# A change to a kernel

A Trainium2 kernel in Tile. Each change is traced through the code before it is run; then its result is given, and at the end why.

## The inputs

From the reference program:

~~~python
D_MODEL = 1024
BATCH = 1
SEQ = 2048
DEPTH = 1
DEC_BATCH = 8
DEC_SEQ = 8
PAST_LEN = 16384
PAGE_SIZE = 128
N_MIXERS = 4
NH = 4
GROUP_WIDTH = D_MODEL // N_MIXERS
HEAD_DIM = GROUP_WIDTH // NH
MIX_WIDTH = N_MIXERS * GROUP_WIDTH
D_FF = 4 * D_MODEL
EPS = 1e-6
RWKV_R_W = 32
RWKV_R_A = 32
RWKV_R_G = 64
RWKV_GN_EPS = 64e-5
GLA_R = 16
GLA_CHUNK = 16
GLA_GATE_NORM = 16.0
DN_CONV = 4
DN_CHUNK = 64
SSM_STATE = 128
SSM_GROUPS = 2
SSM_CONV = 4
SSM_CHUNK = 64
SSM_XBC = GROUP_WIDTH + 2 * SSM_GROUPS * SSM_STATE
RWKV_SIZES = (GROUP_WIDTH, GROUP_WIDTH, GROUP_WIDTH, RWKV_R_W, RWKV_R_A, RWKV_R_G)
GLA_SIZES = (GROUP_WIDTH, GROUP_WIDTH, GROUP_WIDTH, GROUP_WIDTH, GLA_R)
DN_SIZES = (3 * GROUP_WIDTH, GROUP_WIDTH, NH, NH)
SSM_SIZES = (GROUP_WIDTH, SSM_XBC, NH)
RWKV_COLS = sum(RWKV_SIZES)
GLA_COLS = sum(GLA_SIZES)
DN_COLS = sum(DN_SIZES)
SSM_COLS = sum(SSM_SIZES)
IN_SIZES = (RWKV_COLS, GLA_COLS, DN_COLS, SSM_COLS)
P_TOTAL = sum(IN_SIZES)
F32 = jnp.float32
~~~

The reference program's inputs, by name, type and shape:

~~~text
x_prompt: float32 [1, 2048, 1024]
x_sample: float32 [8, 8, 1024]
state_rwkv_shift: float32 [1, 8, 896]
state_rwkv_wkv: float32 [1, 8, 4, 64, 64]
state_gla: float32 [1, 8, 4, 64, 64]
state_dn_conv: float32 [1, 8, 3, 768]
state_dn: float32 [1, 8, 4, 64, 64]
state_ssm_conv: float32 [1, 8, 3, 768]
state_ssm: float32 [1, 8, 4, 64, 128]
c_prompt: float32 [1, 1024]
c_sample: float32 [8, 1024]
ada_w: float32 [1, 1024, 6144]
ada_b: float32 [1, 6144]
norm1_w: float32 [1, 1024]
norm2_w: float32 [1, 1024]
w_in: float32 [1, 1024, 3996]
w_out: float32 [1, 1024, 1024]
w_up: float32 [1, 1024, 4096]
w_down: float32 [1, 4096, 1024]
rwkv_mu: float32 [1, 896]
rwkv_w0: float32 [1, 256]
rwkv_w2: float32 [1, 32, 256]
rwkv_a0: float32 [1, 256]
rwkv_a2: float32 [1, 32, 256]
rwkv_g2: float32 [1, 64, 256]
rwkv_k_k: float32 [1, 256]
rwkv_k_a: float32 [1, 256]
rwkv_r_k: float32 [1, 256]
rwkv_ln_w: float32 [1, 256]
rwkv_ln_b: float32 [1, 256]
gla_gk_w2: float32 [1, 16, 256]
gla_gk_b: float32 [1, 256]
gla_norm_w: float32 [1, 256]
dn_conv_w: float32 [1, 4, 768]
dn_A_log: float32 [1, 4]
dn_dt_bias: float32 [1, 4]
dn_norm_w: float32 [1, 256]
ssm_conv_w: float32 [1, 4, 768]
ssm_conv_b: float32 [1, 768]
ssm_dt_bias: float32 [1, 4]
ssm_A_log: float32 [1, 4]
ssm_D: float32 [1, 4]
ssm_norm_w: float32 [1, 256]
final_norm_w: float32 [1024]
~~~

## The kernel

This version passes the check below. Parts that the changes do not touch are left out, as marked.

~~~python
import math
from contextlib import ExitStack
import numpy as np
import concourse.bass as bass
import concourse.tile as tile
from concourse import mybir
F32 = mybir.dt.float32
F32R = mybir.dt.float32r
U8 = mybir.dt.uint8
AF = mybir.ActivationFunctionType
ALU = mybir.AluOpType
AX = mybir.AxisListType
D = 1024
KT = 8
T_P = 2048
T_S = 64
NT = T_P + T_S
# ... lines 18 to 24 left out
WR, WH, WL = 4, 3, 3
A_SLOTS = [[("a0", "a1") if (i > 0) == (q > 0) else ("a2", "a3") for q in range(len(p))] for i, p in enumerate(A_PASSES)]
PCOLS = {"ada_b": 0, "norm1": 48, "norm2": 56, "final": 64}
NPP = 72
class Dense:
    def __init__(self, es, tc, io):
        self.tc, self.nc, self.io = tc, tc.nc, io
        nc = self.nc
        self.const = es.enter_context(tc.tile_pool(name="const", bufs=1))
        self.wp = es.enter_context(tc.tile_pool(name="wpool", bufs=1))
# ... lines 35 to 41 stand in the diff
        self.ident = c.tile([128, 128], F32, name="ident")
        nc.sync.dma_start(self.ident, io["c_ident"])
        self.ones = c.tile([128, 128], F32, name="ones")
        nc.vector.memset(self.ones, 1.0)
        self.pp = c.tile([128, NPP], F32, name="pp")
        nc.sync.dma_start(self.pp, io["pp"])
        self.biases = {}
        self.x2 = self.dram.tile([128, KT, NT], F32, name="x2d")
    def phase(self, pool, width, temps=4, xs=6, lo_eng=None):
        self.sb, self.W, self.temps, self.xs = pool, width, temps, xs
        self.lo_eng = lo_eng or [self.nc.vector]
    def n(self, p):
        self.uid += 1
        return f"{p}_{self.uid}"
    def bias(self, v):
        if v not in self.biases:
            t = self.const.tile([128, 1], F32, name=f"bias{len(self.biases)}")
# ... lines 59 to 64 left out
    def psum(self, tag="d"):
        if self.aux is None:
            return self.ps.tile([128, 512], F32, tag="d", name=self.n("psd"))
        pool, bufs = (self.ps, DPS) if tag == "d" else (self.aux, dict(t=AUX_T, e=5 - AUX_T)[tag])
        return pool.tile([128, 512], F32, tag=tag, name=self.n("ps" + tag), bufs=bufs)
    def d2(self, tag="d2", bufs=None):
        return self.sb.tile([128, self.W], F32, tag=tag, name=self.n(tag), bufs=bufs or self.temps)
    def act(self, tags, w, bufs=1):
        return [self.sb.tile([128, KT, w], F32R, tag=tag, name=self.n(tag), bufs=bufs) for tag in tags]
    def wload(self, src):
        nc, out = self.nc, []
        for h in range(2):
            raw = self.wp.tile([128, 512], F32, tag="wr", name=self.n("wr"), bufs=WR)
            hi = self.wp.tile([128, 512], F32R, tag="wh", name=self.n("wh"), bufs=WH)
            lo = self.wp.tile([128, 512], F32R, tag="wl", name=self.n("wl"), bufs=WL)
            self.w_dma = nc.sync.dma_start(raw, src[:, h * 512 : h * 512 + 512]).ins.name
            nc.scalar.copy(hi, raw)
            self.lo_i += 1
            self.lo_eng[self.lo_i % len(self.lo_eng)].tensor_tensor(out=lo, in0=raw, in1=hi.bitcast(F32), op=ALU.subtract)
            out.append((hi, lo))
        return out
    def after_w(self, dma):
        self.tc.add_manual_dep(dma.ins, self.w_dma, mybir.DependencyInfo(mybir.DependencyClass.NoSync, mybir.DependencyReason.SCHED_ONLY),
                               reason="weights first")
    def mm3(self, ps, w, ks, first=True, last=True, **kw):
        nc = self.nc
        whi, wlo = w
        for i, (xh, xl) in enumerate(ks):
# ... lines 93 to 96 left out
    def project(self, src, xs, tag="d"):
        w = self.wload(src)
        out = [self.psum(tag)[:, :n] for n, _, _ in xs]
        for h in range(2):
            for ps, (n, hi, lo) in zip(out, xs):
                self.mm3(ps, w[h], [(hi[:, k], lo[:, k]) for k in range(4 * h, 4 * h + 4)], h == 0, h == 1)
        return out
    def ada(self, raw, halves, psum, tmp):
        nc, c = self.nc, self.const
        self.ada_raw, self.ada_halves, self.ada_psum, self.ada_tiles = raw, halves, psum, []
        cT = tmp[:, 0:256].rearrange("p (k b) -> p k b", b=32)
# ... lines 108 to 110 left out
        sg = tmp[:, 256:328].rearrange("p (k b) -> p k b", b=9)
# ... lines 112 to 115 left out
        self.fold4 = tmp[:, 328:337]
# ... lines 117 to 119 left out
        self.mod = c.tile([128, 48, 9], F32, name="mod")
# ... lines 121 to 125 left out
    def ada_part(self, i):
        nc = self.nc
        g, k = (1, 0, 2, 3, 4, 5)[i // 8], i % 8
        raw = self.ada_raw()
        for h in range(2):
            d = nc.sync.dma_start(raw[h], self.io["ada_w"][g, k][:, h * 512 : h * 512 + 512])
            if self.w_dma:
                self.after_w(d)
        self.ada_tiles.append(raw)
# ... lines 135 to 137 left out
        ps = [self.ada_psum() for _ in range(2)]
        for k, w in enumerate(self.ada_tiles):
# ... lines 140 to 148 left out
        nc.vector.tensor_tensor(out=self.mod[:, g * 8 : g * 8 + 8], in0=pt[:, 0:72].rearrange("p (j b) -> p j b", b=9),
                                in1=self.P("ada_b", g * 8, 8).unsqueeze(2).to_broadcast([128, 8, 9]), op=ALU.add)
    def ada_fold(self, A, name, base):
        nc = self.nc
        nc.vector.tensor_scalar(out=A, in0=self.mod[:, base : base + 8, :], scalar1=1.0, scalar2=None, op0=ALU.add)
        w = self.P(name, 0, 8).unsqueeze(2).to_broadcast([128, 8, 9])
        nc.vector.tensor_tensor(out=A, in0=A, in1=w, op=ALU.mult)
    def rstd_bc(self, s, n):
# ... lines 157 to 165 left out
        for p, j0, j1 in ((bw, 0, full), (n % bw, full, nb)):
            if p and j1 > j0:
                nc.scalar.activation(c[:p, j0:j1], ps[:p, j0:j1], AF.Identity, scale=1.0 / D, bias=self.bias(EPS)[:p])
# ... lines 169 to 173 left out
        r = self.d2("rstd", 2)
        nc.scalar.copy(r[:, :n], ps[:, :n])
        return r
    def pow(self, ap, ex, p0=0):
        e = self.bias(ex)[p0 : p0 + ap.shape[0]]
        self.nc.gpsimd.tensor_tensor(out=ap, in0=ap, in1=e.to_broadcast(list(ap.shape)), op=ALU.pow)
# ... lines 180 to 185 left out
    def sumsq(self, s, x, first):
# ... lines 187 to 189 left out
        else:
            q = self.d2()[:, : x.shape[1]]
# ... lines 192 to 197 left out
    def modulate(self, src, r, A, shb, t0, n, hi, lo):
        nc = self.nc
        ns = self.split_cols(t0, n)
        for k in range(KT):
            x = self.xload(src, k, t0, n)
            t = self.d2()
            nc.vector.scalar_tensor_tensor(out=t[:, ns:n], in0=x[:, ns:n], scalar=A[:, k, 0:1], in1=r[:, ns:n],
                                           op0=ALU.mult, op1=ALU.mult)
            sh = self.mod[:, shb + k, 0:1]
            if self.mod_eng() is nc.gpsimd:
                nc.scalar.activation(t[:, ns:n], t[:, ns:n], AF.Identity, bias=sh)
                nc.scalar.copy(hi[:, k, ns:n], t[:, ns:n])
                nc.gpsimd.tensor_tensor(out=lo[:, k, ns:n], in0=t[:, ns:n], in1=hi[:, k, ns:n].bitcast(F32), op=ALU.subtract)
            else:
                nc.scalar.activation(hi[:, k, ns:n], t[:, ns:n], AF.Identity, bias=sh)
                nc.vector.scalar_tensor_tensor(out=lo[:, k, ns:n], in0=t[:, ns:n], scalar=sh,
                                               in1=hi[:, k, ns:n].bitcast(F32), op0=ALU.add, op1=ALU.subtract)
            if ns:
                xs = x[:, :ns]
                nc.vector.tensor_tensor(out=xs, in0=xs, in1=r[:, :ns], op=ALU.mult)
                nc.vector.tensor_tensor(out=self.b8(xs), in0=self.b8(xs), in1=self.m8(A[:, k, 1:9]), op=ALU.mult)
                nc.vector.tensor_tensor(out=self.b8(xs), in0=self.b8(xs), in1=self.m8(self.mod[:, shb + k, 1:9]), op=ALU.add)
                nc.scalar.copy(hi[:, k, :ns], xs)
                nc.vector.tensor_tensor(out=lo[:, k, :ns], in0=xs, in1=hi[:, k, :ns].bitcast(F32), op=ALU.subtract)
    def hold(self, tile):
        self.held = []
        for k in range(KT):
            self.held.append(tile(k))
            self.xget(self.held[k], self.io["xT"], k, *A_PASSES[0][0])
    def xget(self, t, src, k, t0, n):
        self.nc.sync.dma_start(t[:, :n], src[:, k, t0 : t0 + n])
    def xload(self, src, k, t0, n):
        if t0 == 0 and self.held is not None:
            return self.held[k]
        t = self.d2("xp", self.xs) if self.xalloc is None else self.xalloc()
        self.xget(t, src, k, t0, n)
        return t
    def stage_A(self, i, store, between):
        nc = self.nc
        acts = []
        for q, (t0, n) in enumerate(A_PASSES[i]):
# ... lines 239 to 243 left out
            self.held = None
        for j, ct in enumerate([31] + list(range(31))):
# ... lines 246 to 248 left out
            for (t0, n, _, _), ps in zip(acts, self.project(self.io["w_in"][ct], [(n, hi, lo) for _, n, hi, lo in acts])):
                o = self.d2("uo", 2)
                nc.scalar.copy(o[:, :n], ps)
                store(ct, t0, n, o)
    def norm_A(self, t0, n):
        s = self.d2("ssum", 2)
        for k in range(KT):
            self.sumsq(s[:, :n], self.xload(self.io["xT"], k, t0, n)[:, :n], k == 0)
        self.a_rstd[t0, n] = self.rstd_bc(s, n)
    def gated_add(self, dst, ps, base, ct, ns, n):
        nc = self.nc
        nc.vector.scalar_tensor_tensor(out=dst[:, ns:n], in0=ps[:, ns:n], scalar=self.mod[:, base + ct, 0:1], in1=dst[:, ns:n],
                                       op0=ALU.mult, op1=ALU.add)
        if ns:
# ... lines 263 to 279 stand in the diff
                    h = hi[:, q * 4 : q * 4 + 4, j : j + m]
                    nc.scalar.copy(h, p3)
                    nc.vector.tensor_tensor(out=lo[:, q * 4 : q * 4 + 4, j : j + m], in0=p3, in1=h.bitcast(F32), op=ALU.subtract)
            s = self.d2("ssum", 2) if salloc is None else salloc()
            for ct in range(KT):
                ps, = self.project(self.io["w_out"][ct], [(n, hi, lo)], "e")
                x = self.xload(self.io["xT"], ct, t0, n)
                self.gated_add(x, ps, 16, ct, self.split_cols(t0, n), n)
                nc.sync.dma_start(self.x2[:, ct, t0 : t0 + n], x[:, :n])
                self.sumsq(s[:, :n], x[:, :n], ct == 0)
            rs.append((s, n))
        return rs
    def F_mod(self, bi, rs, htags, hbufs=1):
        hs = []
        for (t0, n), r in zip(F_BLOCKS[bi], [self.rstd_bc(s[:, :n], n) for s, n in rs]):
            hi, lo = self.act(htags, n, hbufs)
            self.modulate(self.x2, r, self.A2, 24, t0, n, hi, lo)
            hs.append((n, hi, lo))
        return hs
    def split(self, hi, lo, x):
        nc = self.nc
# ... lines 301 to 342 stand in the diff
            hi = self.wp.tile([128, 512], F32R, tag="wh", name=self.n("wh"), bufs=WH)[:, :wide]
            lo = self.wp.tile([128, 512], F32R, tag="wl", name=self.n("wl"), bufs=WL)[:, :wide]
            self.split(hi, lo, x)
            return hi, lo
        yield parts(a11)
# ... lines 348 to 354 stand in the diff
        yield parts(s1)
        yield parts(a22)
        yield parts(s4)
    def quad(self, srcs, wide, blocks, read):
        ps = {}
        for i, w in enumerate(self.forms_w(srcs, wide)):
            bank, first = (0, 1, 0, 1, 2, 1, 2)[i], i in (0, 1, 4)
            for b, n, xs in blocks:
                if first:
                    ps[b, bank] = self.psum("de"[b])[:, :n]
                p = ps[b, bank]
                hi, lo = xs[i]
                self.mm3(p, w, [(hi[:, k], lo[:, k]) for k in range(wide // 128)], first, True, skip_group_check=True)
                read(b, i, p)
    def up_quad(self, pair, blocks, tmp, out):
        nc = self.nc
        held = {}
        def read(b, i, p):
            n = p.shape[1]
            t = lambda tag: tmp(b, tag)[:, :n]
            if i == 0:
                s = held[b, "s"] = t("s")
                nc.scalar.copy(s, p)
                return
            if i in (1, 3):
                u = held[b, i] = t("u" if i == 1 else "v")
                nc.vector.tensor_tensor(out=u, in0=p, in1=held[b, "s"], op=ALU.add)
                return
            r = t("r")
            if i == 2:
                nc.scalar.activation(r, p, AF.Relu)
            else:
                nc.vector.tensor_tensor(out=r, in0=p, in1=held[b, {4: 3, 5: "s", 6: 1}[i]], op=ALU.add)
                nc.scalar.activation(r, r, AF.Relu)
            nc.scalar.activation(r, r, AF.Square)
            row, col = {2: (0, 0), 4: (1, 1), 5: (1, 0), 6: (0, 1)}[i]
            out(2 * pair + row, 2 * b + col, r)
        self.quad([self.io["w_up"][2 * pair + i] for i in range(2)], 512, blocks, read)
    def F_up(self, bi, hs, ftile, cc):
        nc = self.nc
        tiles = F_BLOCKS[bi]
        b0 = tiles[0][0]
        f = []
        for j in range(4):
            fh, fl = ftile(j)
            for (t0, n), ps in zip(tiles, self.project(self.io["w_up"][cc * 4 + j], hs)):
                o = t0 - b0
                r = self.d2()
# ... lines 403 to 405 left out
                nc.vector.tensor_tensor(out=fl[:, o : o + n], in0=r[:, :n], in1=fh[:, o : o + n].bitcast(F32), op=ALU.subtract)
            f.append((fh, fl))
        return f
    def hidden(self, f_d, cc, take, raws, parts):
        f = []
        for j in range(4):
            raw = take(raws)
            self.nc.sync.dma_start(raw.bitcast(F32), f_d[cc * 4 + j])
            hi, lo = take(parts), take(parts)
            self.split(hi, lo, raw.bitcast(F32))
            f.append((hi, lo))
        return f
    def F_down2(self, tiles, f, acc, cc):
        for c2 in range(4):
            w = self.wload(self.io["w_down"][cc, c2])
            for ci in range(2):
                ct = c2 * 2 + ci
                for i, (o, n) in enumerate(tiles):
# ... lines 424 to 426 left out
    def F_end2(self, acc, t0, o, n):
        nc = self.nc
        s = self.d2("ssum", 2)
# ... lines 430 to 441 left out
    def F_down(self, bi, f, acc, cc, one=None):
        tiles = F_BLOCKS[bi]
        b0 = tiles[0][0]
        for c2 in range(4):
            w = self.wload(self.io["w_down"][cc, c2])
            for ci in range(2):
                ct = c2 * 2 + ci
                for t0, n in tiles if one is None else [one]:
# ... lines 450 to 453 left out
    def F_acc(self, bi, acc):
        tiles = F_BLOCKS[bi]
        b0, n_all = tiles[0][0], sum(n for _, n in tiles)
        self.nc.sync.dma_start(acc, self.x2[:, :, b0 : b0 + n_all])
    def F_end(self, bi, acc, one=None):
        nc = self.nc
        tiles = F_BLOCKS[bi]
        b0 = tiles[0][0]
        for t0, n in tiles if one is None else [one]:
            o = t0 - b0
            s = self.d2("ssum", 2)
# ... lines 465 to 478 left out
S = 256
# ... lines 480 to 485 left out
BUFS = {"t1": 7, "u1": 2, "t2": 5, "u2": 2, "m1": 3, "m2": 2}
# ... lines 487 to 497 left out
    def tile(self, shape, dt, tag, name, bufs=1):
        tag = self.tag(tag)
        return self.pool.tile(shape, dt, tag=tag, name=name, bufs=BUFS.get(tag, bufs))
class Mix:
    def __init__(self, K, es, pcols, const):
        self.K, self.tc, self.nc, self.io = K, K.tc, K.nc, K.io
        nc = self.nc
        self.pc = pcols
        self.sb = Slots(es.enter_context(self.tc.tile_pool(name="mix", bufs=1)))
        self.ps = es.enter_context(self.tc.tile_pool(name="mps", bufs=1, space=bass.MemoryType.PSUM))
        self.const = c = const
# ... lines 509 to 516 left out
    def n(self, p):
        return self.K.n(p)
# ... lines 519 to 525 left out
        return self.sb.tile([128, w], F32, tag=tag, name=self.n(tag), bufs=bufs)
    def f2(self, tag):
        return self.sb.tile([128, 512], F32, tag=tag, name=self.n(tag), bufs=1)
# ... lines 529 to 531 left out
        return self.sb.tile([128, 1024], F32, tag=tag, name=self.n(nm or tag), bufs=1)
    def v3(self, ap, b):
        return ap.rearrange("p (a b) -> p a b", b=b)
    def solve(self, NB, tag, blk=32, merge=True):
# ... lines 536 to 542 left out
        tmp = self.sb.tile([128, 8, 32], F32, tag="Xt", name=self.n("Xt"), bufs=1)
        nc.vector.tensor_copy(X, self.v3(self.x0, 32))
        for j in range(31, 0, -1):
# ... lines 546 to 550 left out
            nc.vector.tensor_tensor(out=tmp[:, :n, :w], in0=X[:, a:hi, j : j + 1].to_broadcast([128, n, w]),
                                    in1=MM[:, j, lo:j].unsqueeze(1).to_broadcast([128, n, w]), op=ALU.mult)
            nc.vector.tensor_tensor(out=X[:, a:hi, lo:j], in0=X[:, a:hi, lo:j], in1=tmp[:, :n, :w], op=ALU.add)
# ... lines 554 to 580 left out
    def init(self):
        nc, c = self.nc, self.const
        for t, src in ((self.mp, self.io["mp"]), (self.mk, self.io["c_masks"]), (self.lw, self.io["lw"]), (self.nb, self.io["nb"][:, 0:2]),
                       (self.x0, self.io["c_x0"])):
            nc.sync.dma_start(t, src)
# ... lines 586 to 614 left out
    def log1p_of(self, eng, p, e):
        eng.tensor_scalar(out=p, in0=e, scalar1=LOG1P[-1], scalar2=None, op0=ALU.mult)
        for co in LOG1P[-2::-1]:
            eng.scalar_tensor_tensor(out=p, in0=p, scalar=co, in1=e, op0=ALU.add, op1=ALU.mult)
    def log1p_wide(self, p, e):
# ... lines 620 to 622 left out
        add = lambda o, a, b: nc.gpsimd.tensor_tensor(out=o, in0=a, in1=b, op=ALU.add)
        e2, c = t(), t()
        pair = lambda o, i: nc.scalar.activation(o, e, AF.Identity, scale=LOG1P[i + 1], bias=self.K.bias(LOG1P[i]))
# ... lines 626 to 641 left out
    def gates(self, od):
# ... lines 643 to 670 left out
        for tt in range(2):
# ... lines 672 to 675 left out
            pl = self.psum()
            nc.tensor.matmul(pl, lhsT=self.m_seg, rhs=r.rearrange("p k h i -> p (k h i)"), start=True, stop=True)
            Lt = L[:, tt].rearrange("p k x -> p (k x)")
            nc.scalar.activation(Lt, pl, AF.Exp)
# ... lines 680 to 700 left out
    def conv_silu(self, uload, ct, hi, wb, bias, t0, outs):
# ... lines 702 to 710 left out
        for q in range(2):
            w = lambda i: self.cw[:, wb + q * 4 + i : wb + q * 4 + i + 1]
            if bias is None:
                nc.scalar.activation(y[:, q], uv[:, q, 3:], AF.Copy, scale=w(3))
            else:
                nc.scalar.activation(y[:, q], uv[:, q, 3:], AF.Identity, scale=w(3), bias=self.cw[:, bias + q : bias + q + 1])
# ... lines 717 to 737 left out
    def gdn(self, uload, yout, t0, od=None, gt=None):
# ... lines 739 to 753 left out
        for i, src in enumerate((qT, kT)):
            sq = self.t()[:, :512].rearrange("p (a b) -> p a b", b=256)
            nc.scalar.activation(sq, src, AF.Square)
# ... lines 757 to 772 left out
        for src, dst, sc in ((kT, kN, gt["el"][:, 0].rearrange("p t h -> p (t h)")), (vT, vN, invs)):
            ps = self.psum()
            for tt in range(2):
                for pr in range(2):
                    x = tt * 256 + pr * 128
                    nc.tensor.transpose(ps[:, x : x + 128], src[:, pr, tt * 128 : tt * 128 + 128], self.K.ident)
# ... lines 779 to 783 left out
        for p, (qo, ko) in enumerate(((0, 64), (192, 128))):
# ... lines 785 to 789 left out
        for hh in range(2):
            hr = 64 * hh
            ps = self.psum()
            for tt in range(2):
                for pr in range(2):
                    x = (tt * 2 + pr) * 128
                    for j, src in enumerate((kT, qT)):
                        for p in range(2):
# ... lines 798 to 800 left out
                            nc.tensor.matmul(ps[b : b + 64, x + j * 64 : x + j * 64 + 64], lhsT=kT[hr : hr + 64, pr, ck : ck + 64],
                                             rhs=src[hr : hr + 64, pr, cq : cq + 64], start=True, stop=True)
            pv = ps.rearrange("p (t r j x) -> p t r j x", t=2, r=2, j=2)
            Lv = L[:, :, 0].rearrange("p t (r h x) -> p t r h x", r=2, h=2)[:, :, :, hh]
            qs = slice(hh * 4, hh * 4 + 4)
# ... lines 806 to 813 left out
        for c in range(4):
# ... lines 815 to 820 left out
            nc.vector.tensor_tensor(out=R[b : b + 64], in0=vN[b : b + 64, tt], in1=ru[b : b + 64, 0:256], op=ALU.subtract)
# ... lines 822 to 847 left out
    def head_norm(self, yN, R, nt, d, sc, eps, eps_ap, wi, z):
# ... lines 849 to 856 left out
        if eps_ap is None:
# ... lines 858 to 863 left out
        if z is not None:
            nc.gpsimd.tensor_tensor(out=yN, in0=yN, in1=z, op=ALU.mult)
    def ssd(self, uload, yout, t0, od=None, gt=None):
# ... lines 867 to 911 left out
        py = self.psum()
# ... lines 913 to 942 left out
    def gla(self, uload, yout, t0, od=None, gt=None):
# ... lines 944 to 949 left out
        for pr in range(2):
# ... lines 951 to 1091 left out
        nc.vector.tensor_scalar(out=h[:, 2:4], in0=P("a0", 0, 2), scalar1=0.5, scalar2=None, op0=ALU.mult)
# ... lines 1093 to 1096 left out
        for pr in range(2):
# ... lines 1098 to 1125 left out
    def rwkv_lora(self, L, n):
# ... lines 1127 to 1131 left out
        for j, o in ((0, 0), (1, 32)):
            ps = self.psum()
            th = self.t()
            for pr in range(2):
                nc.tensor.matmul(ps[:, pr * n : pr * n + n], lhsT=self.lw[o : o + 32, pr * 128 : pr * 128 + 128], rhs=L[o : o + 32, :n],
                                 start=True, stop=True)
                nc.scalar.activation(th[:, pr * n : pr * n + n], ps[:, pr * n : pr * n + n], AF.Tanh, scale=0.5,
                                     bias=self.r_h[:, 2 * j + pr : 2 * j + pr + 1])
            out.append(th)
        return out
    def rwkv(self, uload, yout, t0, od=None, gt=None):
# ... lines 1143 to 1150 left out
        nc.scalar.activation(lw, lw, AF.Identity, scale=e05, bias=self.K.bias(e05))
# ... lines 1152 to 1177 left out
        for pr in range(2):
# ... lines 1179 to 1210 left out
        def second(tl):
# ... lines 1212 to 1231 left out
        for pr in range(2):
# ... lines 1233 to 1262 left out
        self.gn_fold(128, 2, [(slice(0, 64), VP[0:64, :, 0]), (slice(64, 128), VP[64:128, :, 1])], bonus, gN, gc)
# ... lines 1264 to 1310 left out
    def group_norm(self, yN, R, nt, gN, c, src=None, sq=None):
# ... lines 1312 to 1315 left out
        y0 = y4 if src is None else self.v3(src, 64)
        sq = (self.t() if sq is None else sq)[0:R, : nt * 256].rearrange("p (a b) -> p a b", b=64)
# ... lines 1318 to 1321 left out
        nc.vector.tensor_tensor(out=y4, in0=y0, in1=b8(st[:, 0:g]), op=ALU.subtract)
# ... lines 1323 to 1329 left out
    def sample_init(self):
        nc, c = self.nc, self.const
# ... lines 1332 to 1341 left out
    def s_inter(self, st, act, slots):
# ... lines 1343 to 1345 left out
        for pr in range(2):
            for b in range(8):
                for hh in range(2):
                    hs = slice(64 * hh, 64 * hh + 64)
# ... lines 1350 to 1354 left out
    def s_expand(self, src, rows):
        nr = rows.stop - rows.start
        x = self.t()[:, :512].rearrange("p (a b) -> p a b", b=64)
        self.nc.gpsimd.tensor_tensor(out=x[rows], in0=src.unsqueeze(1).to_broadcast([nr, 8, 64]),
# ... lines 1359 to 1362 left out
    def rwkv_s(self, uload):
# ... lines 1364 to 1399 left out
        for pr in range(2):
            nc.tensor.transpose(ps[0:64, pr * 128 : pr * 128 + 128], v[:, pr], self.K.ident)
        nc.scalar.copy(VP[0:64], ps[0:64, 0:256])
        t2 = lambda: self.t()[:, :128].rearrange("p (a b) -> p a b", b=n)
        kh, sq, k2, rk = t2(), t2(), t2(), t2()
        thv = self.v3(tha[:, :128], n)
        for pr in range(2):
# ... lines 1407 to 1413 left out
        for pr in range(2):
# ... lines 1415 to 1428 left out
        for pr in range(2):
# ... lines 1430 to 1440 left out
        for hh in range(2):
            hs = slice(64 * hh, 64 * hh + 64)
# ... lines 1443 to 1446 left out
            qs = slice(hh * 2, hh * 2 + 2)
# ... lines 1448 to 1453 left out
        for pr in range(2):
# ... lines 1455 to 1461 left out
        for pr in range(2):
# ... lines 1463 to 1477 left out
        for pr in range(2):
            py = self.psum()
            for hh in range(2):
                hd = pr * 2 + hh
                vx = self.s_expand(VP[:, hd * 64 : hd * 64 + 64], slice(0, 128))
# ... lines 1483 to 1488 left out
        self.gn_fold(64, 1, [(slice(0, 64), VP[0:64].unsqueeze(1))], ns[0:64, 0:4], gN[0:64, 0:1], gc)
        self.group_norm(yN, 64, 1, gN[0:64, 0:1], gc)
        self.s_yout(yN, 0)
    def gates_s(self, od):
# ... lines 1493 to 1515 left out
        pl = self.psum()
        nc.tensor.matmul(pl, lhsT=self.m8_seg, rhs=r.rearrange("p k i -> p (k i)"), start=True, stop=True)
        Lf = L.rearrange("p k x -> p (k x)")
        nc.scalar.activation(Lf, pl, AF.Exp)
# ... lines 1520 to 1534 left out
        for pr in range(2):
# ... lines 1536 to 1540 left out
    def conv_silu_s(self, uload, ct, hi, wb, bias, init):
# ... lines 1542 to 1545 left out
        for q in range(2):
# ... lines 1547 to 1550 left out
            if bias is None:
                nc.scalar.activation(yq, uv[:, q, :, 3:], AF.Copy, scale=w(3))
            else:
                nc.scalar.activation(yq, uv[:, q, :, 3:], AF.Identity, scale=w(3), bias=self.cw[:, bias + q : bias + q + 1])
# ... lines 1555 to 1570 left out
    def gdn_s(self, uload, gt):
# ... lines 1572 to 1586 left out
        s1, s2 = self.v3(sq[:, 0:128], 64), self.v3(sq[:, 128:384], 128)
        nc.scalar.activation(s1, qT, AF.Square)
        nc.scalar.activation(s2, kT, AF.Square)
        for pr in range(2):
            nc.tensor.matmul(sm[0:64, pr * 2 : pr * 2 + 2], lhsT=s1[:, pr], rhs=self.hm, start=True, stop=True)
            nc.tensor.matmul(sm[:, 4 + pr * 2 : 6 + pr * 2], lhsT=s2[:, pr], rhs=self.hm, start=True, stop=True)
# ... lines 1593 to 1603 left out
        for src, dst, sc in ((kT, kN, gt["el"][:, 0]), (vT, vN, invs)):
            ps = self.psum()
            for pr in range(2):
                nc.tensor.transpose(ps[:, pr * 128 : pr * 128 + 128], src[:, pr], self.K.ident)
# ... lines 1608 to 1615 left out
        for hh in range(2):
            hs = slice(64 * hh, 64 * hh + 64)
            ps = self.psum()
            for pr in range(2):
                for j, src in enumerate((kT[hs, pr, 0:64], qT[hs, pr])):
                    x = pr * 128 + j * 64
                    nc.tensor.matmul(ps[64:128, x : x + 64], lhsT=kT[hs, pr, 0:64], rhs=src, start=True, stop=True)
            pv = ps[64:128, 0:256].rearrange("p (r j x) -> p r j x", r=2, j=2)
            Lv = gt["L"][64:128, 0].rearrange("p (r h x) -> p r h x", r=2, h=2)[:, :, hh]
            qs = slice(hh * 2, hh * 2 + 2)
# ... lines 1626 to 1634 left out
        for pr in range(2):
# ... lines 1636 to 1638 left out
        nc.vector.tensor_tensor(out=R[64:128], in0=vN[64:128], in1=ru[64:128, 0:256], op=ALU.subtract)
# ... lines 1640 to 1651 left out
        self.s_update(S0, lambda hd: kN[64:128, hd * 64 : hd * 64 + 64], lambda hd: w[64:128, hd * 64 : hd * 64 + 64], slice(64, 128),
# ... lines 1653 to 1658 left out
        for pr in range(2):
# ... lines 1660 to 1668 left out
    def ssd_s(self, uload, gt):
# ... lines 1670 to 1678 left out
        R = slice(0, 64)
# ... lines 1680 to 1682 left out
        for pr in range(2):
            nc.tensor.transpose(ps[R, pr * 128 : pr * 128 + 128], xT[:, pr], self.K.ident)
            nc.tensor.transpose(ps[R, 256 + pr * 128 : 384 + pr * 128], BT[:, pr], self.K.ident)
        t1, t2 = self.t(), self.t()
        xD, xdt, xde, BN = t1[R, 0:256], t1[R, 256:512], t2[R, 0:256], t2[R, 256:512]
# ... lines 1688 to 1698 left out
        for i, tag in enumerate(("KQ", "MM")):
# ... lines 1700 to 1709 left out
        py = self.psum()
# ... lines 1711 to 1720 left out
        for i, Z0 in enumerate(Zh):
            zv = Z0.rearrange("p b h d -> p (b h) d")
            nc.gpsimd.tensor_tensor(out=zv, in0=zv, in1=el[:, 16 * i : 16 * i + 16].unsqueeze(2).to_broadcast([128, 16, 64]), op=ALU.mult)
        for hd in range(4):
# ... lines 1725 to 1727 left out
            for i, Z0 in enumerate(Zh):
                nc.vector.tensor_tensor(out=Z0[:, :, hd], in0=Z0[:, :, hd], in1=self.v3(ps[:, 256 * i : 256 * i + 256], 64), op=ALU.add)
        for i, Z0 in enumerate(Zh):
# ... lines 1731 to 1735 left out
    def gla_s(self, uload, od):
# ... lines 1737 to 1742 left out
        for pr in range(2):
            pz = ps[:, pr * 64 : pr * 64 + 64]
            nc.tensor.matmul(pz, lhsT=self.gw[:, pr * 128 : pr * 128 + 128], rhs=od[0:16, 0:64], start=True, stop=True)
            nc.scalar.activation(az[:, pr], pz, AF.Abs, bias=self.P("gk_b", pr))
# ... lines 1747 to 1749 left out
        nc.vector.tensor_tensor(out=zm, in0=zm, in1=l, op=ALU.subtract)
        b8 = v2()
        self.cumsum(fl(b8), fl(zm), 8)
        q, k, v = (self.t("u", 3)[:, :128].rearrange("p (a b) -> p a b", b=64) for _ in range(3))
        for i, x in enumerate((q, k, v)):
            for j in range(2):
                uload(x[:, j].rearrange("p (b x) -> p b x", x=8), TG + 2 * i + j)
        R = slice(0, 64)
        ps = self.psum()
        for pr in range(2):
# ... lines 1760 to 1762 left out
        l8 = self.K.bias(-math.log(8.0))
        q1, k1, k7, E = v2(), v2(), v2(), v2()
        i16 = 1.0 / 16
        nc.scalar.activation(E, b8, AF.Exp, scale=i16, bias=l8)
# ... lines 1767 to 1773 left out
        nc.vector.tensor_tensor(out=g8(E), in0=last.to_broadcast([128, 16, 8]), in1=g8(b8), op=ALU.subtract)
# ... lines 1775 to 1780 left out
        for hh in range(2):
            hs = slice(64 * hh, 64 * hh + 64)
# ... lines 1783 to 1787 left out
        for pr in range(2):
# ... lines 1789 to 1794 left out
        for pr in range(2):
# ... lines 1796 to 1806 left out
        self.s_yout(yN, 1)
MC = [("mu", 7), ("w0", 2), ("a0", 2), ("k_k", 2), ("k_a", 2), ("r_k", 2), ("gk_b", 2), ("dn_cw", 24), ("ssm_cw", 24), ("ssm_cb", 6)]
def mcols():
    o, d = 0, {}
    for n, w in MC:
        d[n] = o
        o += w
    d["_n"] = o
    return d
# ... lines 1816 to 1824 stand in the diff
class Lanes:
    def __init__(self, tc):
        self.tc, self.cur = tc, None
        self.at = {"1": 0, "2": 0, "dense": 1000000}
    def level(self):
        self.at["1"] = self.at["2"] = max(self.at["1"], self.at["2"])
    def use(self, lane):
        if self.cur:
            self.at[self.cur] = self.tc.cur_priority
        self.cur = lane
        self.tc.cur_priority = self.at[lane]
def build(tc, io):
    nc = tc.nc
    with ExitStack() as es:
        lo = [nc.gpsimd, nc.vector]
        lanes = Lanes(tc)
        lanes.use("dense")
        K = Dense(es, tc, io)
        tiles = [tn for p in A_PASSES for tn in p]
        u_d = [[K.dram.tile([128, n], F32, name=f"u{ct}_{i}") for i, (_, n) in enumerate(tiles)] for ct in range(32)]
        y_d = [K.dram.tile([S if b < 8 else T_S, D], F32, name=f"yd{b}") for b in range(9)]
        def store(ct, t0, n, o):
            i = [t for t, _ in tiles].index(t0)
# ... lines 1848 to 1852 left out
        def pieces(t0, n):
            for i, (a, w) in enumerate(tiles):
                lo, hi = max(t0, a), min(t0 + n, a + w)
                if lo < hi:
                    yield i, lo - a, lo - t0, hi - lo
        def uload(dst, ct, t0, n, rows=128):
            for i, a, o, w in pieces(T_S + t0, n):
                nc.sync.dma_start(dst[:, o : o + w], u_d[ct][i][0:rows, a : a + w])
        def uload_s(dst, ct):
            (i, a, _, w), = pieces(0, T_S)
            nc.sync.dma_start(dst, u_d[ct][i][:, a : a + w].rearrange("p (b x) -> p b x", x=8))
# ... lines 1864 to 1875 stand in the diff
        K.phase(p1s, AW, 3, 3, lo)
        M = Mix(K, pm, mcols(), p1s)
        tags = [("r", t) for t in ("AR", "KB", "KBn", "VP", "G2")] + [("d", t) for t in ("L", "KQ", "MM")]
        turn, more = [0], []
        def ada_halves():
            M.sb.who("r")
            return [M.t(w=520)[:, 0:512] for _ in range(2)]
        def ada_raw():
            i = turn[0]
            turn[0] += 1
            if 8 <= i < 14:
                if not more:
                    a = p1s.tile([128, 2, 1024], F32, tag="a3 a0 a1".split()[(i - 8) // 2], name=K.n("ada"), bufs=1)
                    more.extend([a[:, 1], a[:, 0]])
                raw = more.pop()
            else:
                who, tag = tags[i % len(tags)]
                M.sb.who(who)
                raw = M.p4(tag, "ada")
            return [raw[:, 0:512], raw[:, 512:1024]]
# ... lines 1896 to 1904 left out
        def sample():
            M.sb.who("d")
            od = M.sb.tile([48, 256], F32, tag="od", name="od_s", bufs=1)
            (j, a, _, w), = pieces(0, T_S)
# ... lines 1909 to 1915 left out
        M.yout_s = lambda m, yN: nc.sync.dma_start(y_d[8][:, m * 256 : m * 256 + 256], yN[0:T_S, 0])
        done, first = 0, {}
        for i in range(len(A_PASSES)):
            def between(j):
                if i == 0:
                    K.ada_part(16 + j)
                if i == len(A_PASSES) - 1 and j == OUT_AT:
                    first["rs"] = K.F_out(0, yload, ("a0", "a1"))
                if i == len(A_PASSES) - 1 and j == MOD_AT:
                    first["hs"] = K.F_mod(0, first["rs"], ("a0", "a1"))
# ... lines 1926 to 1930 left out
            end = sum(n for p in A_PASSES[: i + 1] for _, n in p) - T_S
# ... lines 1932 to 1950 left out
        pl = es.enter_context(tc.tile_pool(name="left", bufs=1, side="left", reuse_waits="tile"))
        hs = first["hs"]
        for bi in range(SMALL):
            final = bi == SMALL - 1
            n = F_BLOCKS[bi][0][1]
            acc = p1s.tile([128, KT, n], F32, tag="a2", name=K.n("acc"), bufs=1)
            f0 = p1s.tile([128, 2, 4, n], F32R, tag="a3", name=K.n("f"), bufs=1)
            K.F_acc(bi, acc)
            for cc in range(8):
                f = K.F_up(bi, hs, lambda j: (f0[:, 0, j], f0[:, 1, j]), cc)
                if cc == 7:
                    rs = K.F_out(bi + 1, yload, ("a0", "a1"))
                    if final:
                        rs2 = K.F_out(bi + 2, yload, ("a0", "a1"), slice(0, 1), salloc=lambda: pl.tile([128, BIG], F32, tag="ssum", name=K.n("ssum"), bufs=2))
                K.F_down(bi, f, acc, cc)
            if not final:
                hs = K.F_mod(bi + 1, rs, ("a0", "a1"))
                K.F_end(bi, acc)
        K.aux = es.enter_context(tc.tile_pool(name="aux", bufs=1, space=bass.MemoryType.PSUM))
        K.phase(pl, BIG, D2_BUFS, None, lo)
        K.xalloc = K.d2
        two = (SMALL, SMALL + 1)
        W2 = 4 * BIG
        slots = {}
        def slot(pool, tag):
            slots[tag] = pool.tile([128, W2], F32R, tag=tag, name=K.n("sl"), bufs=1)
            return slots[tag]
# ... lines 1978 to 1984 stand in the diff
        p1.__exit__(None, None, None)
        pr = es.enter_context(tc.tile_pool(name="right", bufs=1, side="right", reuse_waits="tile"))
        K.phase(pl, BIG, D2_BUFS, None, lo)
# ... lines 1988 to 2002 stand in the diff
        acc = []
        for ct, tag in enumerate(["x12", "x13"] + [f"z{i}" for i in range(6)]):
            t = slot(pl if tag[0] == "x" else pr, tag).bitcast(F32)
            nc.sync.dma_start(t, K.x2[:, ct, T0:])
            acc.append(t)
        turn = {id(raws): 0, id(free): 0}
        def take(tags):
            tag = tags[turn[id(tags)] % len(tags)]
            turn[id(tags)] += 1
            return slot(pl if tag[0] == "x" else pr, tag)
        tiles4 = [(i * BIG, BIG) for i in range(4)]
# ... lines 2014 to 2023 left out
class HalfTiles:
    def __init__(self, halves):
        self.halves = halves
    def __getitem__(self, key):
        p, k = key[0], key[1]
        if isinstance(k, int):
            return self.halves[k // 4][(p, k % 4) + tuple(key[2:])]
        return self.halves[k.start // 4][(p, slice(k.start % 4, k.start % 4 + k.stop - k.start)) + tuple(key[2:])]
# ... lines 2032 to 2091 left out
def _results(r):
# ... lines 2093 to 2106 left out
    return tuple(np.ascontiguousarray(a) for a in out)
# ... lines 2108 to 2119 left out
~~~

## The check

Each version is built for the chip and then run in the instruction-level simulator with its race detector on. The run must end, and the outputs must be finite and agree with the reference within bounds. A version can fail by a data race, a semaphore race, a deadlock, NaN or inf, wrong values, a read of memory that it has not written, or a refusal by the build. The simulator fills memory that was never written with NaN and refuses most reads of bytes that still belong to an earlier tile. Tile gives a tile its slot at its first write; tiles of one tag take their slots in the order in which the code first writes them, while other ready work may be reordered; a deadlock over slots is found when the kernel is built.

## Change 1, to the kernel above

~~~diff
--- before.py
+++ after.py
@@ -35,7 +35,7 @@
         self.ps = es.enter_context(tc.tile_pool(name="dps", bufs=DPS, space=bass.MemoryType.PSUM))
         self.dram = es.enter_context(tc.tile_pool(name="dram", bufs=1, space=bass.MemoryType.DRAM))
         self.uid = self.lo_i = self.mod_i = 0
-        self.held = self.aux = self.w_dma = self.xalloc = None
+        self.held = self.aux = self.w_dma = self.xalloc = self.dsh = None
         self.a_rstd = {}
         nc.scalar.preload_act_table_set("exp_and_others")
         c = self.const
@@ -263,17 +263,20 @@
             q = self.d2()[:, :ns]
             nc.vector.tensor_tensor(out=self.b8(q), in0=self.b8(ps[:, :ns]), in1=self.m8(self.mod[:, base + ct, 1:9]), op=ALU.mult)
             nc.vector.tensor_tensor(out=dst[:, :ns], in0=dst[:, :ns], in1=q, op=ALU.add)
-    def F_out(self, bi, yload, ytags, which=slice(None), act=None, salloc=None):
+    def F_out(self, bi, yload, ytags, which=slice(None), act=None, salloc=None, yall=None):
         nc = self.nc
         rs = []
         for t0, n in F_BLOCKS[bi][which]:
             hi, lo = (act or self.act)(ytags, n)
             for j in range(0, n, 128):
                 m = min(128, n - j)
+                ya = yall and yall(t0 + j, m)
                 for q in range(2):
                     ps = self.psum("t")
                     for k in range(4):
-                        if k % 2 == 0:
+                        if ya is not None:
+                            yc = ya[:, q * 512 + k // 2 * 256 :]
+                        elif k % 2 == 0:
                             yc = yload(t0 + j, m, q * 2 + k // 2)
                         nc.tensor.transpose(ps[:, k * m : k * m + m], yc[:m, k % 2 * 128 : k % 2 * 128 + 128], self.ident[:m, :m])
                     p3 = ps[:, : 4 * m].rearrange("p (k m) -> p k m", m=m)
@@ -301,42 +304,57 @@
         nc.scalar.copy(hi, x)
         self.lo_i += 1
         self.lo_eng[self.lo_i % len(self.lo_eng)].tensor_tensor(out=lo, in0=x, in1=hi.bitcast(F32), op=ALU.subtract)
-    def forms_x(self, bi, rs, slot):
+    def forms_x(self, bi, rs, slot, out, tmp):
         nc = self.nc
         (ta, n), (tb, _) = F_BLOCKS[bi]
+        if self.dsh is None:
+            self.dsh = self.const.tile([128, 4], F32, name="dsh")
+            nc.vector.tensor_tensor(out=self.dsh, in0=self.mod[:, 28:32, 0], in1=self.mod[:, 24:28, 0], op=ALU.subtract)
         ra, rb = [self.rstd_bc(s[:, :n], n) for s, n in rs]
-        out = [tuple(slot(2 * i + j).bitcast(F32R).rearrange("p (k n) -> p k n", k=4) for j in range(2)) for i in range(7)]
+        out += [tuple(slot(2 * i + j).rearrange("p (k n) -> p k n", k=4) for j in range(2)) for i in range(7)]
         for k in range(4):
             q = {}
-            for name, kk, t0, r in (("11", k, ta, ra), ("12", k, tb, rb), ("22", k + 4, tb, rb), ("21", k + 4, ta, ra)):
-                x = self.xload(self.x2, kk, t0, n)
-                t = x[:, :n]
+            for name, kk, t0, r in (("12", k, tb, rb), ("11", k, ta, ra), ("22", k + 4, tb, rb), ("21", k + 4, ta, ra)):
+                t = q[name] = tmp(k, False)[:, :n]
+                self.xget(t, self.x2, kk, t0, n)
                 nc.vector.scalar_tensor_tensor(out=t, in0=t, scalar=self.A2[:, kk, 0:1], in1=r[:, :n], op0=ALU.mult, op1=ALU.mult)
-                nc.scalar.activation(t, t, AF.Identity, bias=self.mod[:, 24 + kk, 0:1])
-                q[name] = t
-            sub = lambda a, b, eng: (lambda o: (eng.tensor_tensor(out=o, in0=a, in1=b, op=ALU.subtract), o)[1])(self.d2()[:, :n])
-            put = lambda i, x: self.split(out[i][0][:, k], out[i][1][:, k], x)
-            put(0, q["11"])
-            t1 = sub(q["12"], q["11"], nc.vector)
-            t2 = sub(q["22"], t1, nc.vector)
-            put(1, t2)
-            put(2, q["21"])
-            put(3, sub(q["22"], q["12"], nc.gpsimd))
+            def sub(a, b, eng, o=None):
+                o = tmp(k, True)[:, :n] if o is None else o
+                eng.tensor_tensor(out=o, in0=a, in1=b, op=ALU.subtract)
+                return o
+            def put(i, x, sh=None):
+                hi, lo = out[i][0][:, k], out[i][1][:, k]
+                if sh is None:
+                    self.split(hi, lo, x)
+                else:
+                    nc.scalar.activation(hi, x, AF.Identity, bias=sh)
+                    nc.vector.scalar_tensor_tensor(out=lo, in0=x, scalar=sh, in1=hi.bitcast(F32), op0=ALU.add, op1=ALU.subtract)
+            s0, s1, ds = self.mod[:, 24 + k, 0:1], self.mod[:, 28 + k, 0:1], self.dsh[:, k : k + 1]
+            t1 = sub(q["12"], q["11"], nc.gpsimd)
+            put(0, q["11"], s0)
+            put(2, q["21"], s1)
+            yield
+            u = sub(q["22"], t1, nc.vector)
+            v = sub(q["22"], q["12"], nc.gpsimd, q["12"])
+            put(1, u, s1)
+            w = sub(q["21"], u, nc.gpsimd, q["21"])
             put(4, t1)
-            put(5, sub(q["21"], t2, nc.gpsimd))
-            put(6, q["22"])
-        return out
+            yield
+            put(6, q["22"], s1)
+            put(3, v, ds)
+            put(5, w)
+            yield
     def forms_w(self, srcs, wide):
         nc = self.nc
+        ws = lambda: self.sb.tile([128, 512], F32, tag="ws", name=self.n("ws"), bufs=4)[:, :wide]
         raw = {}
-        for h in range(2):
-            for i, src in enumerate(srcs):
-                t = self.wp.tile([128, 512], F32, tag="wr", name=self.n("wr"), bufs=WR)
-                nc.sync.dma_start(t[:, :wide], src[:, h * wide : h * wide + wide])
-                raw[i, h] = t[:, :wide]
+        for i, h in ((0, 0), (1, 0), (1, 1), (0, 1)):
+            t = ws() if (i, h) == (1, 0) else self.wp.tile([128, 512], F32, tag="wr", name=self.n("wr"), bufs=WR)[:, :wide]
+            nc.sync.dma_start(t, srcs[i][:, h * wide : h * wide + wide])
+            raw[i, h] = t
         a11, a12, a21, a22 = raw[0, 0], raw[0, 1], raw[1, 0], raw[1, 1]
-        def comb(a, b, op):
-            o = self.sb.tile([128, 512], F32, tag="ws", name=self.n("ws"), bufs=4)[:, :wide]
+        def comb(a, b, op, out=None):
+            o = ws() if out is None else out
             nc.gpsimd.tensor_tensor(out=o, in0=a, in1=b, op=op)
             return o
         def parts(x):
@@ -348,7 +366,7 @@
         s1 = comb(a21, a22, ALU.add)
         s2 = comb(s1, a11, ALU.subtract)
         yield parts(s2)
-        s3 = comb(a11, a21, ALU.subtract)
+        s3 = comb(a11, a21, ALU.subtract, a21)
         s4 = comb(a12, s2, ALU.subtract)
         yield parts(a12)
         yield parts(s3)
@@ -1816,9 +1834,8 @@
 SAMPLE = 0
 OUT_AT = 10
 MOD_AT = 26
-D2_BUFS = 9
-OUT_P = 1
-MOD_P = 5
+D2_BUFS = 6
+SOLO = 12
 SMALL = sum(len(b) == 1 for b in F_BLOCKS)
 NB = max(map(len, F_BLOCKS))
 BIG = max(n for b in F_BLOCKS[SMALL:] for _, n in b)
@@ -1864,12 +1881,14 @@
         def yout(m, t0, yN):
             nc.sync.dma_start(y_d[t0 // S][:, m * 256 : m * 256 + 256].rearrange("(t p) c -> p t c", p=128), yN)
         def yload(t0, m, q):
-            t = (K.d2("xp", K.xs) if K.xalloc is None else K.xalloc())[:, :256]
+            t = K.d2("xp", K.xs)[:, :256]
+            yget(t, t0, m, slice(q * 256, q * 256 + 256))
+            return t
+        def yget(t, t0, m, cols):
             for b, a0, a1 in [(8, 0, T_S)] + [(b, T_S + b * S, T_S + b * S + S) for b in range(8)]:
                 lo, hi = max(t0, a0), min(t0 + m, a1)
                 if lo < hi:
-                    nc.sync.dma_start(t[lo - t0 : hi - t0], y_d[b][lo - a0 : hi - a0, q * 256 : q * 256 + 256])
-            return t
+                    nc.sync.dma_start(t[lo - t0 : hi - t0], y_d[b][lo - a0 : hi - a0, cols])
         p1 = tc.tile_pool(name="phase1", bufs=1, side="right")
         pm = ExitStack()
         p1s = p1.__enter__()
@@ -1978,7 +1997,16 @@
         def y_act(tags, n):
             t = [slot(pr, tag).rearrange("p (k n) -> p k n", k=4) for tag in tags]
             return [HalfTiles(t[:2]), HalfTiles(t[2:])]
-        x2 = K.forms_x(two[0], rs, lambda i: slot(pl, f"x{i}"))
+        def yall(t0, m):
+            t = slot(pr, yslots.pop(0)).bitcast(F32)[:, :1024]
+            yget(t, t0, m, slice(0, 1024))
+            return t
+        yslots = ["z6", "z7", "z8"]
+        x2, x3 = [], []
+        small = lambda tag, bufs: pl.tile([128, BIG], F32, tag=tag, name=K.n(tag), bufs=bufs)
+        first_x = lambda k, second: (small("s2", 3) if second else pl.tile([128, 512], F32, tag="ws", name=K.n("xw"), bufs=4)) if k % 2 else K.d2()
+        for _ in K.forms_x(two[0], rs, lambda i: slot(pl, f"x{i}"), x2, first_x):
+            pass
         K.phase(p1s, AW, 3, 3, lo)
         K.xalloc = None
         K.F_end(SMALL - 1, acc)
@@ -1988,15 +2016,19 @@
         f_d = [K.dram.tile([128, W2], F32, name=f"fd{i}") for i in range(32)]
         T0 = F_BLOCKS[two[0]][0][0]
         K.xalloc = lambda: pr.tile([128, BIG], F32, tag="r2", name=K.n("r2"), bufs=3)
-        tmp = lambda b, tag: K.xalloc() if tag == "r" else K.d2()
+        tmp = lambda b, tag: K.xalloc() if tag == "r" else K.d2() if b else small("s2", 3)
         fout = lambda ct, q, r: nc.sync.dma_start(f_d[ct][:, q * BIG : q * BIG + BIG], r)
-        for p in range(16):
-            if p == OUT_P:
-                rs2 += K.F_out(two[1], yload, [f"z{i}" for i in range(4)], slice(1, 2), act=y_act)
-            if p == MOD_P:
-                x3 = K.forms_x(two[1], rs2, lambda i: slot(pr, f"z{i}"))
+        late = list(range(16 - SOLO, 16))
+        for i, p in enumerate(late):
             K.up_quad(p, [(0, BIG, x2)], tmp, fout)
-        for p in range(16):
+            if i == 0:
+                rs2 += K.F_out(two[1], yload, ["z0", "z2", "z3", "z4"], slice(1, 2), act=y_act, yall=yall)
+                mod = K.forms_x(two[1], rs2, lambda i: slot(pr, f"z{i}"), x3, lambda k, second: K.d2())
+            if i > 0:
+                next(mod, None)
+        for p in range(16 - SOLO):
+            K.up_quad(p, [(0, BIG, x2), (1, BIG, x3)], tmp, fout)
+        for p in late:
             K.up_quad(p, [(1, BIG, x3)], tmp, fout)
         raws = [f"x{i}" for i in range(4)]
         free = [f"x{i}" for i in range(4, 12)] + [f"z{i}" for i in range(6, 14)]
~~~

### Trace

1. The hunks, in order.
   - `__init__`: adds `self.dsh = None`.
   - `F_out`: new `yall`; the transposes can read one [m, 1024] y tile in place of `yload` pieces.
   - `forms_x`: becomes a generator with three `yield`s per k. It fills a caller's list `out`, takes temporaries from `tmp(k, second)`, folds the shift into `put`, and adds the const tile `dsh` [128, 4].
   - `forms_w`: load order changes, one of four raws moves to tag "ws", and `s3` is written over `a21`.
   - Constants: `D2_BUFS` 9 to 6, `SOLO = 12`; `OUT_P` and `MOD_P` removed.
   - `yload`/`yget`: the copy loop is factored out with a column argument.
   - `build`, first part: `yall` on slots z6, z7, z8; first `forms_x` drained by a `for`; tags "s2" (3) and "ws" (4).
   - `build`, quad loops: 12 solo quads for block 0, with `F_out` and the second `forms_x` interleaved; 4 joint quads; 12 solo quads for block 1.

2. `dsh`. It is written once on VectorE as `self.mod[:, 28:32, 0] - self.mod[:, 24:28, 0]`, on the first generator's first trip. Reads come later, at `put(3, v, ds)`. The second generator finds it non-None, with the tile already written. Both operands are SBUF and start at partition 0. Closed.

3. Does the algebra survive moving the shift? Call s0 the shift of rows k and s1 that of rows k+4; raw values omit it.
   - t1 = 12 - 11: the shift is s0 - s0 = 0, and `put(4, t1)` adds none.
   - u = 22 - t1: the shift is s1, matching `put(1, u, s1)`.
   - v = 22 - 12: the shift is s1 - s0, matching `ds`.
   - w = 21 - u: the shift is 0, matching `put(5, w)`.
   - Items 0, 2 and 6 take s0, s1 and s1.
   
   All seven agree. In the shifted `put`, `hi` = x + sh on ScalarE and `lo` = (x + sh) - hi on VectorE, the same form `modulate` uses.

4. In-place writes in `forms_x`. `v` overwrites 12 after `t1` read it and after `v` itself reads it. `w` overwrites 21 after `put(2, q["21"], s1)`. Tile orders these write-after-read pairs. Temporaries: an even k in the first call takes four `K.d2()` plus t1 and u, six in all, equal to `D2_BUFS`. An odd k takes four "ws" and two "s2" against 4 and 3 slots. The first tile of the next k of the same parity is a reuse of one whose readers precede it in the code. No cycle over slots follows from this.

5. `forms_w`. The yields are a11, s2, a12, s3, s1, a22, s4. `a21` is read by `s1`, then by `s3`, which writes over it; no later yield names `a21`. "ws" per quad holds a21, s1, s2 and s4: four, against 4. "wr" holds three of 4. All four operands are SBUF, legal for GpSimd. Closed.

6. `F_out` with `yall`. For q=1, k=3 the read starts at 512 + 256 = 768, then takes columns 128 to 256, giving 896..1024. This equals the old piece index q*2 + k//2 = 3, second half. `yget` with `slice(0, 1024)` writes all 1024 columns. The list `yslots` has three names, popped once per 128-row step. The size of `BIG` lies in lines left out, so whether three suffice cannot be formed.

7. Up-quad temporaries for block 0: s, u and v come from "s2" with 3 slots. `s` lives until i=5, `u` until i=6 and `v` until i=4. The following quad's `s` reuses the slot of an earlier tile, whose readers are already written in the code. Closed.

8. The interleaving. Does the second generator run to its end? `late = list(range(16 - SOLO, 16))` is 4..15, twelve entries, with i = 0..11.
   - At i=0: quad 4 runs, then `F_out`, then `mod = K.forms_x(...)`. This only creates the generator; its body has not begun. `if i > 0` is false, so there is no `next`.
   - At i=1: the first `next` runs from the head (`rstd_bc`, `out +=`, k=0) to the yield after `put(2, ...)`.
   - At i=2: up to the yield after `put(4, t1)`, k=0. At i=3: through `put(5, w)`, k=0.
   - At i=6: the third yield of k=1. At i=9: the third yield of k=2.
   - At i=10: k=3, first yield. At i=11: k=3, second yield, after `put(4, t1)`.
   
   There are 11 calls of `next`, and 4 × 3 = 12 segments. The twelfth, holding `put(6, q["22"], s1)`, `put(3, v, ds)` and `put(5, w)` for k=3, is not reached.

9. Could some other line run it? The loops `for p in range(16 - SOLO)` and the second `for p in late` follow directly in the same hunk, and neither names `mod`. A generator that is dropped does not run its remaining body. So before the joint quads, x3 lacks hi and lo for items 3, 5 and 6 at k=3.

10. Who reads those bytes? `self.quad` has `wide = 512`, so `mm3` gets `[(hi[:, k], lo[:, k]) for k in range(wide // 128)]`, which is k = 0..3, for every i in 0..6. At joint quad p=0, b=1, i=3, it reads x3[3] at k=3: slots z6 and z7, columns 3*BIG to 4*BIG. Item 5 reads z10 and z11; item 6 reads z12 and z13. `slot(pr, ...)` made new tiles there, of which only the k = 0..2 parts were written.

11. What stands in those bytes? Pool "right" was opened after `p1.__exit__`, over space other tiles used. z7 was also a y tile of `yall`, but under an earlier tile of that tag; the new x3 tile never wrote its k=3 quarter. The check refuses a read of bytes that belong to an earlier tile and fills never-written bytes with NaN. Either way the first offence is the matmul's read, on every schedule, because the writing instruction is absent from the program.

12. The first generator for comparison: `for _ in K.forms_x(...): pass` exhausts it, so all twelve segments run and x2 is complete. The block-0 solo quads therefore read fully written tiles.

13. Weighing: the algebra, slot counts and in-place writes close. The step count of the second generator does not: eleven resumes against twelve segments leaves six k=3 slices unwritten and then read by the matmuls of block 1. Left-out sizes might bring a build complaint, but no printed line shows one. A missing write is neither a race nor a slot cycle, and NaN in outputs could come only after the refused read. The forecast is a failure by reading memory not written for its tile.

Verdict before the run: it reads memory that it has not written, or goes out of bounds (chance of passing: 3 in 100).

### Result

The version read memory that it had not written, or went out of bounds.

~~~text
RuntimeError: Attempt to read data for sbuf tensor sl_5211_28266 (id: 4157) accessed memory that's potentially conflicting with
  - a1_4869_26675 (line 73, 
~~~

## Trying a fix

Steps 8 to 11 found it. `sl_5211_28266` is a `slot` tile, most likely one of x3's z6, z7 or z10 to z13. The cut message lists `a1_4869_26675`, made at line 73, as a conflicting tile. A repair must run `mod`'s twelfth segment before the joint quads.

~~~diff
--- before.py
+++ after.py
@@ -2027,4 +2027,6 @@
             if i > 0:
                 next(mod, None)
+        for _ in mod:
+            pass
         for p in range(16 - SOLO):
             K.up_quad(p, [(0, BIG, x2), (1, BIG, x3)], tmp, fout)
~~~

The added loop resumes `mod` after its eleven calls, so `put(6)`, `put(3)` and `put(5)` for k=3 are written before block 1 reads x3. That segment takes no new tile: its operands already hold their six `K.d2()` slots, and the joint quads' temporaries come later. A fault hidden behind the refused read, in the block 1 quads or the down pass, remains possible; the printed slot counts show none. Chance of passing: 88 in 100.

The patched version passed the check.

The run confirms that block 1's operands lacked a write and that nothing hidden behind it fails the check; the patched version was not run on a chip. The patch cures the fault by tracing the missing writes and keeps the change whole. The last two segments are now traced back to back after the last solo quad. Of the six `K.d2()` tiles of k=3, the added segment has only three as operands: `q["22"]`, `v` and `w`. Calling `next` at i = 0 as well would also make twelve calls, but was not run.

## Why change 1 failed

The rule that decides the case is that a generator's body runs only as far as it is resumed, so instructions past the yield where it is last left are never part of the program. It comes from Python; the check supplies the other half, refusing a read of bytes that still belong to an earlier tile. Before the change, `forms_x` was an ordinary function, and its call traced all four k before it returned `out`. A chip would be harmed: by the code, block 1's matmuls would take leftover bytes as operands.

The trace in hindsight. The forecast was right. Step 8 decided it, by counting eleven resumes against twelve segments; steps 9 to 11 carried it to the read.

The result settles step 11's doubt: the refusal came as a conflict with an earlier tile. Step 6's three `yslots` rested on an unseen `BIG`; the patched version keeps them and passed.

To carry over. When a function becomes a generator, count the segments that its yields cut over all trips against the resumes made, and check that each segment that writes an output has run before that output is read.
